# A change to a kernel

A Trainium2 kernel in Tile for eight cores. Each change is traced through the code before it is run; then its result is given, and at the end why.

## The inputs

From the reference program:

~~~python
D_MODEL = 1024
BATCH = 1
SEQ = 128
DEPTH = 1
DEC_BATCH = 1
DEC_SEQ = 1024
PAST_LEN = 128
GRID_W = 64
RWKV_WIDTH = D_MODEL // 2
HEAD_SIZE = 64
RWKV_HEADS = RWKV_WIDTH // HEAD_SIZE
CONV_WIDTH = D_MODEL - RWKV_WIDTH
CONV_GROUPS = 8
DECAY_LORA = 64
AAA_LORA = 64
GATE_LORA = 128
D_FF = 4 * D_MODEL
RWKV_SPLITS = (RWKV_WIDTH, RWKV_WIDTH, RWKV_WIDTH, DECAY_LORA, DECAY_LORA, AAA_LORA, AAA_LORA, GATE_LORA)
RWKV_OFFSETS = [int(o) for o in np.cumsum(RWKV_SPLITS)[:-1]]
RWKV_COLS = int(sum(RWKV_SPLITS))
IN_COLS = RWKV_COLS + 3 * CONV_WIDTH
NORM_EPS = 1e-6
GN_EPS = HEAD_SIZE * 1e-5
kernel_name = "hybrid_rwkv7_shortconv_diffusion_step"
_first_inputs = setup_float32
_narrow_inputs = setup_float32
~~~

The reference program's inputs, by name, type and shape, before any split over the cores:

~~~text
x_prompt: bfloat16 [1, 128, 1024]
x_sample: bfloat16 [1, 1024, 1024]
c: bfloat16 [1, 1024]
state_rwkv_fwd: bfloat16 [1, 1, 8, 64, 64]
state_rwkv_bwd: bfloat16 [1, 1, 8, 64, 64]
c_ctx: bfloat16 [1024]
w_mod: bfloat16 [1, 1024, 6144]
b_mod: bfloat16 [1, 6144]
norm1_g: bfloat16 [1, 1024]
w_in: bfloat16 [1, 1024, 3456]
mu_shift: bfloat16 [1, 1920]
w0_f: bfloat16 [1, 512]
w_w2_f: bfloat16 [1, 64, 512]
w0_b: bfloat16 [1, 512]
w_w2_b: bfloat16 [1, 64, 512]
a0_f: bfloat16 [1, 512]
w_a2_f: bfloat16 [1, 64, 512]
a0_b: bfloat16 [1, 512]
w_a2_b: bfloat16 [1, 64, 512]
w_g2: bfloat16 [1, 128, 512]
k_k: bfloat16 [1, 512]
k_a: bfloat16 [1, 512]
r_k: bfloat16 [1, 8, 64]
ln_x_w: bfloat16 [1, 512]
ln_x_b: bfloat16 [1, 512]
conv_w: bfloat16 [1, 3, 512]
conv_gain: bfloat16 [1, 512]
w_out: bfloat16 [1, 1024, 1024]
norm2_g: bfloat16 [1, 1024]
w_ff1: bfloat16 [1, 1024, 4096]
w_ff2: bfloat16 [1, 4096, 1024]
final_g: bfloat16 [1024]
~~~

## The kernel

This version passes the check below. Parts that the changes do not touch are left out, as marked.

~~~python
import math
import ml_dtypes
import numpy as np
import concourse.bass as bass
import concourse.tile as tile
from concourse import mybir
F32 = mybir.dt.float32
BF = mybir.dt.bfloat16
F16 = mybir.dt.float16
AL = mybir.AluOpType
AF = mybir.ActivationFunctionType
ALL = [list(range(8))]
ES = math.exp(-0.5)
X8 = ("core_a", "core_b", "hbm")
def input_shard_spec():
    spec = {}
    for n in ("w0_f", "w0_b", "a0_f", "a0_b", "k_k", "k_a", "ln_x_w", "ln_x_b"):
        spec[n] = (None, X8)
    for n in ("w_w2_f", "w_w2_b", "w_a2_f", "w_a2_b", "w_g2", "conv_w"):
        spec[n] = (None, None, X8)
    spec["r_k"] = (None, X8, None)
    spec["state_rwkv_fwd"] = (None, None, X8, None, None)
    spec["state_rwkv_bwd"] = (None, None, X8, None, None)
    return spec
def _consts():
    p = np.arange(128)
    q = p % 64
    j = np.arange(64)
    c = np.arange(128)
    parts = {}
    off = 0
    cols = []
    def add(name, a):
        nonlocal off
        a = np.asarray(a, np.float32)
        parts[name] = (off, a.shape[1])
        off += a.shape[1]
        cols.append(a)
    lt = (q[:, None] < j[None, :]).astype(np.float32)
    le = (q[:, None] <= j[None, :]).astype(np.float32)
    gt = (q[:, None] > j[None, :]).astype(np.float32)
    ge = (q[:, None] >= j[None, :]).astype(np.float32)
    same = (p[:, None] // 64 == c[None, :] // 64).astype(np.float32)
    add("id", np.eye(128))
    add("i64", (q[:, None] == j[None, :]))
    add("mk0", np.concatenate([lt, le, lt, le, gt], 1))
    add("mk1", np.concatenate([gt, ge, gt, ge, lt], 1))
    pc, cc = p[:, None], c[None, :]
    add("t0", np.concatenate([same * (pc <= cc), same * (pc < cc), same * (pc > cc)], 1))
    add("t1", np.concatenate([same * (pc >= cc), same * (pc > cc), same * (pc < cc)], 1))
    add("cent", np.eye(128) - same / 64.0)
    add("blk", same / 64.0)
    return np.concatenate(cols, 1).astype(ml_dtypes.bfloat16), parts
def kernel(tc, ins, outs):
    nc = tc.nc
    V, S, P, T = nc.vector, nc.scalar, nc.gpsimd, nc.tensor
    pid = nc.partition_id()
    NT = 9
    TOK = 1152
    GR = [(0, 512), (512, 512), (1024, 128)]
    import contextlib
    es = contextlib.ExitStack()
    with es:
        P0 = es.enter_context(tc.tile_pool(name="p0", bufs=1))
        BIG = es.enter_context(tc.tile_pool(name="big", bufs=1))
        PSC = [contextlib.ExitStack()]
        PSP = [PSC[0].enter_context(tc.tile_pool(name="ps", bufs=8, space=bass.MemoryType.PSUM))]
        def bank(dt=F32, n=512):
            if side[0]:
                return PSP[0].tile([128, n], dt, name="sbank", tag="sbank", bufs=2)
            return PSP[0].tile([128, n], dt, name="bank", tag="bank")
        side = [False]
        def psum_pool(name, bufs):
            PSC[0].close()
            PSC[0] = contextlib.ExitStack()
            PSP[0] = PSC[0].enter_context(tc.tile_pool(name=name, bufs=bufs, space=bass.MemoryType.PSUM))
        def pw(n):
            t = bank()
            for _ in range(n):
                T.matmul(t[:], lhsT=ident, rhs=C[:, 0:512], start=True, stop=True)
        MS = contextlib.ExitStack()
        MS.enter_context(tc.manual_schedule(engines={mybir.EngineType.SP, mybir.EngineType.Pool, mybir.EngineType.PE}))
        warmt = P0.tile([1, 8], F32, name="warmt")
        V.memset(warmt[:], 0.0)
        cs_raw = P0.tile([128, 2, 8], BF, name="cs_raw")
        nc.sync.dma_start(out=cs_raw[:, 0, :], in_=ins["c"][0, :].rearrange("(p j) -> p j", j=8))
        nc.scalar.dma_start(out=cs_raw[:, 1, :], in_=ins["c_ctx"][:].rearrange("(p j) -> p j", j=8))
        S.activation(warmt[:], warmt[:], AF.Tanh)
        x_sb = BIG.tile([128, NT, 1024], BF, name="x_sb", offset=0)
        hT = BIG.tile([128, 8, TOK], BF, name="hT", offset=18432)
        w_in = BIG.tile([128, 8, 480], BF, name="w_in", offset=36864)
        wm1 = BIG.tile([128, 8, 256], BF, name="wm1", offset=44544)
        wm2 = BIG.tile([128, 8, 512], BF, name="wm2", offset=48640)
        wmv = ins["w_mod"][0].rearrange("(p j) n -> p j n", j=8)
        xo = BIG.tile([128, 2, 1024], BF, name="xo", offset=59136)
        nc.sync.dma_start(out=x_sb[:, 8, :], in_=ins["x_prompt"][0])
        nc.sync.dma_start(out=xo[:, 0, :], in_=ins["x_sample"][0, bass.ds(pid * 128, 128), :])
        nc.sync.dma_start(out=wm1[:], in_=wmv[:, :, bass.ds(pid * 256, 256)])
        cnp, cpos = _consts()
        CW = cnp.shape[1]
        ctab = nc.inline_tensor(cnp, name="ctab")
        C = P0.tile([128, CW], BF, name="C")
        nc.sync.dma_start(out=C[:, 0:192], in_=ctab[:, 0:192])
        for i in range(2):
            nc.sync.dma_start(out=x_sb[:, i, :], in_=ins["x_sample"][0, i * 128:(i + 1) * 128, :])
        def cst(n):
            o, w = cpos[n]
            return C[:, o:o + w]
        ident = cst("id")
        NR = 35
        CKK, CKA, CRK, CLW, CLB, CML, CMR, CMV, CCV, CA0, CN2, CCG, CFG = 0, 1, 2, 3, 4, 5, 6, 7, 8, 11, 12, 20, 28
        NR = 36
        prm = P0.tile([NR, 128], BF, name="prm")
        mu = ins["mu_shift"]
        def lds(out, in_):
            nc.sync.dma_start(out=out, in_=in_)
        w0r = P0.tile([1, 128], BF, name="w0r")
        lw = P0.tile([128, 2, 128], BF, name="lw")
        csg = P0.tile([128, 2, 8], F32, name="csg")
        cs = P0.tile([128, 8, 2], BF, name="cs")
        S.activation(csg[:], cs_raw[:], AF.Tanh, scale=0.5)
        V.tensor_scalar(csg[:], csg[:], 0.5, 0.5, AL.mult, AL.add)
        V.tensor_tensor(cs[:].rearrange("p j v -> p v j"), csg[:], cs_raw[:], AL.mult)
        prg = P0.tile([14, 128], BF, name="prg")
        nc.scalar.dma_start(out=prg[8:10], in_=ins["b_mod"][0, bass.ds(pid * 256, 256)].rearrange("(a b) -> a b", b=128))
        nc.scalar.dma_start(out=prg[0:8], in_=ins["norm1_g"][0].rearrange("(a b) -> a b", b=128))
        nc.scalar.dma_start(out=prg[10:14], in_=ins["b_mod"][0, bass.ds(pid * 512 + 2048, 512)].rearrange("(a b) -> a b", b=128))
        pm = bank()
# ... lines 129 to 131 left out
        epsn = P0.tile([128, 3], F32, name="epsn")
# ... lines 133 to 135 left out
        mhalf = P0.tile([128, NT], F32, name="mhalf")
        V.memset(mhalf[:], -0.5)
        ones = P0.tile([128, 384], BF, name="ones")
# ... lines 139 to 141 left out
        row1 = P0.tile([128, 6], F32, name="row1")
        all1 = P0.tile([128, 8, 6], F32, name="all1")
        ss = P0.tile([128, 2], F32, name="ss")
        with tc.tile_pool(name="junk", bufs=1) as JP:
            jk = JP.tile([128, 2, 1024], BF, name="jk")
# ... lines 147 to 152 left out
        g1c = P0.tile([128, 14], F32, name="g1c")
        V.tensor_copy(g1c[:], pgb[:, 0:14])
        V.tensor_tensor(row1[:, 0:4].rearrange("p (b v) -> p b v", v=2), pm[:, 0:4].rearrange("p (b v) -> p b v", v=2),
                        g1c[:, 8:10].unsqueeze(2).to_broadcast([128, 2, 2]), AL.add)
        with tc.collective(replica_groups=ALL, shared_outs=[all1[:]], sems=1) as cc:
            n = cc.remote_dma_broadcast_einops(all1[:], row1[:], remote_sem=cc.sems[0], repeat="R p f -> S p R f")
# ... lines 159 to 162 left out
        V.memset(w_in[:, :, 0:96], 0.0)
        V.tensor_scalar(prm[:], row1[0:NR, 4:5].to_broadcast([NR, 128]), 0.0, None, AL.mult)
        V.tensor_scalar(lw[:], row1[:, 4:5].unsqueeze(2).to_broadcast([128, 2, 128]), 0.0, None, AL.mult)
        for i in range(2, 8):
            nc.sync.dma_start(out=x_sb[:, i, :], in_=ins["x_sample"][0, i * 128:(i + 1) * 128, :])
# ... lines 168 to 172 left out
        def ldp(out, in_):
            P.dma_start(out=out, in_=in_)
# ... lines 175 to 193 left out
        def rsq(out, in_, eps):
            tl = P0.tile([128, 144], F32, name="sqv", bufs=1)
            ps = out.start_partition()
            t = tl[ps:ps + in_.shape[0], 0:in_.shape[1]]
            S.activation(t, in_, AF.Sqrt, bias=eps)
            V.reciprocal(out, t)
        dg_ = BIG.tile([128, NT, 128], BF, name="dg_", offset=56832)
# ... lines 201 to 204 left out
        sh1 = P0.tile([128, 8, 2], F32, name="sh1")
        gs1 = P0.tile([128, 8, 2], F32, name="gs1")
# ... lines 207 to 209 left out
        V.tensor_scalar(gs1[:].rearrange("p (r b) v -> p r (b v)", b=2), all1[:, 4:8, 0:4], 1.0, None, AL.add)
        V.tensor_tensor(gs1[:], gs1[:], g1c[:, 0:8].unsqueeze(2).to_broadcast([128, 8, 2]), AL.mult)
        for i in range(4, 9):
            V.tensor_scalar(dg_[:, i, :], ident, all1[:, i, 4:5] if i < 8 else row1[:, 5:6], 32.0, AL.mult, AL.mult)
        tg = [(0, 4), (4, 4), (8, 1)]
        for gi, (t0, nt) in enumerate(tg):
            for m in range(8):
# ... lines 217 to 219 left out
                if gi == 2:
                    T.matmul(pwu[:, 0:256], lhsT=ident, rhs=x_sb[:, m, 0:256], start=True, stop=True)
                v = 1 if gi == 2 else 0
                o = hT[:, m, t0 * 128:(t0 + nt) * 128]
                if m % 2 == 0:
                    V.tensor_scalar(o, pb[:, 0:nt * 128], gs1[:, m, v:v + 1], sh1[:, m, v:v + 1], AL.mult, AL.add)
                else:
                    S.activation(o, pb[:, 0:nt * 128], AF.Identity, bias=sh1[:, m, v:v + 1], scale=gs1[:, m, v:v + 1])
        wo = P0.tile([128, 8, 1024], BF, name="wo")
        wg2 = P0.tile([128, 64], BF, name="wg2")
        s0r = P0.tile([64, 128], BF, name="s0r")
# ... lines 231 to 241 left out
        pc = P0.tile([128, NR], F32, name="pc")
# ... lines 243 to 245 left out
        def col(i):
            return pc[:, i:i + 1]
        omu = P0.tile([128, 3], F32, name="omu")
        hmu = P0.tile([128, 3], F32, name="hmu")
        V.tensor_scalar(omu[:], pc[:, CML:CML + 3], -1.0, 1.0, AL.mult, AL.add)
        V.tensor_scalar(hmu[:], pc[:, CML:CML + 3], 0.5, None, AL.mult)
        hka = P0.tile([128, 3], F32, name="hka")
# ... lines 253 to 256 left out
        A2 = A2c.enter_context(tc.tile_pool(name="a2", bufs=1))
        def big(name, dt=BF, sh=None, tag=None):
            return A2.tile(sh or [128, TOK], dt, name=name, tag=tag or name)
# ... lines 260 to 264 left out
        def padv(z, np_):
            return (z[np_, 0:1056].rearrange("p (r c) -> p r c", c=66), z[np_, 1056:1186])
        def mixed(c0, M, mi, out, np_, zi, before, after):
            st = stmp[zi]
            zs, zp = padv(zh[zi], np_)
            so = st[np_, 0:1024].rearrange("p (r c) -> p r c", c=64)
            for gi, (t0, n) in enumerate(GR):
# ... lines 272 to 278 left out
                if gi < 2:
# ... lines 280 to 282 left out
                    V.tensor_tensor(so[:, g8, :], zs[:, g8, 0:64], zs[:, g8, 2:66], AL.add)
                else:
                    S.activation(zp[:, 1:129], pb[np_, 0:128], AF.Copy, scale=hmu[np_, mi:mi + 1])
                    V.tensor_tensor(st[np_, 1024:1152], zp[:, 0:128], zp[:, 2:130], AL.add)
# ... lines 287 to 291 left out
        for _ in mixed(0, 96, 0, zl, slice(0, 96), 0, lambda sl, pb, n: None, lambda sl, pb, n: S.activation(zl[0:16, sl], zl[0:16, sl], AF.Tanh)):
# ... lines 293 to 306 left out
        sqk = BIG.tile([128, 512], BF, name="sqk", offset=63232)
        nkk = P0.tile([128, 1], F32, name="nkk")
        V.tensor_scalar(nkk[:], col(CKK), -1.0, None, AL.mult)
        rkcb = P0.tile([128, 1], BF, name="rkcb")
        V.tensor_copy(rkcb[:], col(CRK))
        for _ in mixed(96, 128, 1, rk, slice(0, 128), 1, lambda sl, pb, n: None, lambda sl, pb, n: None):
# ... lines 313 to 316 left out
        nk = P0.tile([128, NT], F32, name="nk")
        nkh = P0.tile([128, 2, NT], BF, name="nkh")
# ... lines 319 to 334 left out
        def kkb(gi):
            i0, nt = rg[gi]
            sl = slice(i0 * 128, (i0 + nt) * 128)
            tl = slice(i0, i0 + nt)
            V.tensor_copy(nkh[:, 0, tl], nk[:, tl])
            V.tensor_tensor(nkh[:, 1, tl], nk[:, tl], nkh[:, 0, tl], AL.subtract)
            pb = bank()
            for k in range(nt):
                for q in range(2):
                    T.matmul(pb[:, k * 128:(k + 1) * 128], lhsT=nkh[:, q, i0 + k:i0 + k + 1].to_broadcast([128, 128]), rhs=ident,
                             start=(q == 0), stop=(q == 1))
            V.tensor_tensor(kkT[:, sl], pb[:, 0:nt * 128], kraw[:, sl], AL.mult)
# ... lines 347 to 350 left out
        KR = big("KR", BF, [128, TOK])
        DR = big("DR", BF, [128, 18, 3, 64])
        kt, be, ke, bee = big("kt"), big("be"), big("ke"), big("bee", tag="stmp1")
        late = {}
        P.memset(DR[:, :, 2, :], 0.0)
        grp_done = set()
        def grp(gi):
            i0, nt = rg[gi]
            n = nt * 128
            EX = big("EX%d" % gi, BF, [128, 4, n], tag="mk%d" % gi)
# ... lines 361 to 367 left out
            for k in range(nt):
                i = i0 + k
                T.matmul(pb[:, k * 128:(k + 1) * 128], lhsT=wl[:, i * 128:(i + 1) * 128], rhs=lw[:, 0, :], start=True, stop=False)
                T.matmul(pb[:, k * 128:(k + 1) * 128], lhsT=ones[0:1, 0:128], rhs=w0r[:], start=False, stop=True)
            S.activation(sw[:, i0:i0 + nt, :], pb[:, 0:n].rearrange("p (a b) -> p a b", b=128), AF.Tanh, scale=0.5)
            V.tensor_scalar(sw[:, i0:i0 + nt, :], sw[:, i0:i0 + nt, :], 0.5, 0.5, AL.mult, AL.add)
# ... lines 374 to 383 left out
            for kind in range(3):
# ... lines 385 to 390 left out
                if kind == 0:
# ... lines 392 to 394 left out
                    V.tensor_tensor(kt[:, sl], kd[:, sl], E2, AL.mult)
                    V.tensor_tensor(DR[:, c0:c1, 1, :], rT[:, sl].rearrange("p (c t) -> p c t", t=64), E1c, AL.mult)
                elif kind == 1:
                    S.activation(E0, pb[:, 0:n], AF.Exp, scale=-ES)
                else:
                    S.activation(Ee, pb[:, 0:n], AF.Exp, scale=-ES)
                yield
# ... lines 402 to 404 left out
            for d in range(2):
                hs = slice(64 * d, 64 * d + 64)
                P.tensor_tensor(DR[hs, c0:c1, 0, :], cst("i64")[hs].unsqueeze(1).to_broadcast([64, c1 - c0, 64]),
                                E1c[hs, :, (63 if d == 0 else 0):(64 if d == 0 else 1)].to_broadcast([64, c1 - c0, 64]), AL.mult)
            grp_done.add(gi)
            yield
            if "pr" not in late:
                late["pr"] = big("pr", tag="stmp0")
            P.tensor_tensor(late["pr"][:, sl], kd[:, sl], rT[:, sl], AL.mult)
        g0 = grp(0)
        next(g0)
        pw(2)
        next(g0)
        next(zv)
        next(g0)
        for _ in range(3):
            pw(3)
            next(g0)
        next(g0)
        V.tensor_copy(wo[:, 0, 0:1], al[:, 0:1])
        w1 = []
        w1v = ins["w_ff1"][0].rearrange("(k p) f -> p k f", p=128)
        send = P0.tile([128, 8, 144], BF, name="send")
        rcv = P0.tile([128, 8, 144], BF, name="rcv")
        HP = [slice(0, 64), slice(64, 128)]
        xT = P0.tile([128, 8, 144], BF, name="xT")
        mod2 = P0.tile([128, 4, 8, 2], F32, name="mod2")
        mexp = P0.tile([128, 4, 8, 144], BF, name="mexp")
        G1 = P0.tile([128, 576], BF, name="G1")
        G2 = P0.tile([128, 576], BF, name="G2")
        def par(ap, i0, nb, h):
            return ap.rearrange("p (i h t) -> p i h t", h=2, t=64)[:, i0:i0 + nb, h, :]
        def side_mod():
            pm2 = bank()
# ... lines 439 to 441 left out
            row2 = P0.tile([128, 4, 2], F32, name="row2")
            V.tensor_tensor(row2[:], pm2[:, 0:8].rearrange("p (b v) -> p b v", v=2), g1c[:, 10:14].unsqueeze(2).to_broadcast([128, 4, 2]), AL.add)
            with tc.collective(replica_groups=ALL, shared_outs=[mod2[:]], sems=1) as cc:
                n = cc.remote_dma_broadcast_einops(mod2[:].rearrange("p q (u b) v -> p (q u) (b v)", b=4), row2[:].rearrange("p b v -> p (b v)"),
# ... lines 446 to 456 left out
            for q in range(4):
                P.tensor_copy(mexp[:, q, :, 0:128], mod2[:, q, :, 0:1].to_broadcast([128, 8, 128]))
                P.tensor_copy(mexp[:, q, :, 128:144], mod2[:, q, :, 1:2].to_broadcast([128, 8, 16]))
            for _ in range(6):
                yield
# ... lines 462 to 469 left out
        def side_v():
# ... lines 471 to 474 left out
            for i in range(NT):
                T.matmul(ps1[:, i * 64:(i + 1) * 64] if i < 8 else ps2[:, 0:64], lhsT=vT[0:64, i * 128:(i + 1) * 128],
                         rhs=cent if i < 8 else ident[0:64, 0:64], start=True, stop=True)
            S.copy(VT[:, 0:8], ps1[:].rearrange("p (i x) -> p i x", x=64))
            S.copy(VT[:, 8], ps2[:, 0:64])
# ... lines 480 to 491 left out
        def side_conv():
# ... lines 493 to 497 left out
            for gi, (t0, n) in enumerate(GR):
# ... lines 499 to 502 left out
                if gi < 2:
                    V.tensor_tensor(us[:, gi * 8:gi * 8 + 8, 1:65], pb[64:128, :].rearrange("p (r c) -> p r c", c=64),
                                    hc[64:128, t0:t0 + n].rearrange("p (r c) -> p r c", c=64), AL.mult)
                else:
                    V.tensor_tensor(up[:, 1:129], pb[64:128, 0:128], hc[64:128, t0:t0 + n], AL.mult)
                yield
            dcv = P0.tile([128, 3, 64], BF, name="dcv")
            for w in range(3):
                V.tensor_scalar(dcv[64:128, w, :], cst("i64")[64:128], pc[64:128, CCV + w:CCV + w + 1], None, AL.mult)
            for gi, (t0, n) in enumerate(GR):
                pb = bank()
                for w in range(3):
                    rhs = us[:, gi * 8:gi * 8 + 8, w:w + 64] if gi < 2 else up[:, w:w + 128]
                    T.matmul(pb[64:128, 0:n], lhsT=dcv[64:128, w, :], rhs=rhs, start=(w == 0), stop=(w == 2))
                if gi < 2:
                    V.tensor_tensor(send[64:128, gi * 4:gi * 4 + 4, 0:128], pb[64:128, :].rearrange("p (r c) -> p r c", c=128),
                                    gb[64:128, t0:t0 + n].rearrange("p (r c) -> p r c", c=128), AL.mult)
                else:
                    V.tensor_tensor(send[64:128, :, 128:144], pb[64:128, 0:128].rearrange("p (r c) -> p r c", c=16),
                                    gb[64:128, t0:t0 + n].rearrange("p (r c) -> p r c", c=16), AL.mult)
                yield
            with tc.collective(replica_groups=ALL, shared_outs=[rcv[64:128]], sems=1) as cc:
                n = cc.remote_dma_broadcast_einops(rcv[64:128], send[64:128], remote_sem=cc.sems[0], rearrange="R p S f -> S p R f")
                cc.wait_inc(cc.sems[0], n, acquire=[rcv[64:128]])
            for j in range(4):
                t = BIG.tile([128, 8, 1024], BF, name="w1_%d" % j, offset=4096 + 16384 * j)
                P.tensor_copy(t[64:128, 0:8:4, 0:1], send[64:128, 0:2, 143:144])
                for k in range(2):
                    nc.sync.dma_start(out=t[:, 4 * k:4 * k + 4], in_=w1v[:, 4 * k:4 * k + 4, j * 1024:(j + 1) * 1024])
                w1.append(t)
            for (i0, nb) in ((8, 1), (0, 8)):
                o0, n = i0 * 64, nb * 64
                sl = slice(o0, o0 + n)
                pbn = bank()
                pgx = bank()
                for h in range(2):
                    T.matmul(pbn[HP[h], 0:n], lhsT=rkcb[:].to_broadcast([128, 64]), rhs=par(late['pr'][:], i0, nb, h), start=True, stop=True)
                    T.matmul(pgx[HP[h], 0:n], lhsT=wg2[:], rhs=par(gl[:], i0, nb, h), start=True, stop=True)
                    V.tensor_tensor(G2[HP[h], sl].rearrange("p (k t) -> p k t", t=64),
                                    pbn[HP[h], 0:n].rearrange("p (k t) -> p k t", t=64), par(vT[0:64, :], i0, nb, h), AL.mult)
                yield
                S.activation(G1[:, sl], pgx[:, 0:n], AF.Copy, scale=col(CLW))
                V.scalar_tensor_tensor(G2[:, sl], G2[:, sl], col(CLB), pgx[:, 0:n], AL.add, AL.mult)
                yield
            for _ in range(4):
                yield
            sq2 = A2.tile([128, 8, 144], BF, name="sq2", tag="rT")
            cr = P0.tile([128, 144], F32, name="cr")
            S.activation(sq2[64:128], rcv[64:128], AF.Square)
            pb = bank()
            for r in range(8):
                T.matmul(pb[:, 0:144], lhsT=ones[64:128, 128:256], rhs=sq2[64:128, r, :], start=(r == 0), stop=(r == 7))
            yield
            rsq(cr[64:128], pb[64:128, 0:144], epsn[64:128, 0:1])
            yield
            for r in range(8):
                V.scalar_tensor_tensor(rcv[64:128, r], rcv[64:128, r], pc[64:128, CCG + r:CCG + r + 1], cr[64:128], AL.mult, AL.mult)
                yield
        MRN = big("MRN", BF, [128, 18, 3, 64])
        MKI = {0: (0, 0), 1: (0, 1), 2: (0, 2), 7: (1, 0), 6: (1, 1), 5: (1, 2), 8: (2, 0), 3: (2, 1), 4: (2, 2)}
        MKT = {}
        def mkv(i):
            a, b = MKI[i]
            if a not in MKT:
                tl = big("MK%d" % a, BF, [128, 4, 512], tag="mk%d" % a) if a < 2 else big("MK2", BF, [128, 4, 512])
                MKT[a] = tl[:].rearrange("p a x -> p (a x)")[:, 0:1920].rearrange("p (i d x) -> p i d x", i=3, d=2)
            return MKT[a][:, b]
        UUL = []
        def UUt():
            if not UUL:
                UUL.append(big("UU", BF, [128, NT, 2, 64], tag="zl"))
            return UUL[0]
        VT = big("VT", BF, [128, NT, 64])
        Sh = big("Sh", BF, [128, 18, 64], tag="e")
        Sf = P0.tile([128, 64], BF, name="Sf")
        cent = cst("cent")[0:64, 0:64]
        V.memset(Sh[0:64, 16, :], 0.0)
        V.memset(Sh[64:128, 17, :], 0.0)
        psum_pool("psw", 5)
        yb01 = PSP[0].tile([128, 512], F32, name="yb", bufs=1)
        YB = [yb01[:, 0:256], yb01[:, 256:512]]
        for yb in (yb01,):
            T.matmul(yb[:], lhsT=DR[:, 0, 2, 0:1].to_broadcast([128, 128]), rhs=C[:, 0:512], start=True, stop=False)
        WPc = contextlib.ExitStack()
        WP = WPc.enter_context(tc.tile_pool(name="wp", bufs=8))
        def cp(eng, o, i_):
            if eng == 0:
                S.copy(o, i_)
            else:
                V.tensor_copy(o, i_)
        def step(d, c, cn):
            dp = slice(64 * d, 64 * d + 64)
            pb = bank()
            T.matmul(pb[dp, 0:64], lhsT=MRN[dp, c, 0, :], rhs=Sh[dp, c, :], start=True, stop=True)
            o = Sf[dp, :] if cn is None else Sh[dp, cn, :]
            V.tensor_tensor(o, pb[dp, 0:64], MRN[dp, c, 2, :], AL.add)
        done = set()
        rr_ = [0]
        fb = [0, 15]
        def unit(i):
            ts_ = slice(i * 128, (i + 1) * 128)
            pt = bank(BF, 1024)
            T.transpose(pt[:, 0:128], KR[:, ts_], ident)
            T.transpose(pt[:, 128:256], ke[:, ts_], ident)
            T.transpose(pt[:, 256:384], bee[:, ts_], ident)
            TM = WP.tile([128, 512], BF, name="TM", bufs=5)
            S.copy(TM[:, 0:384], pt[:, 0:384])
            yield
            SN = WP.tile([128, 2, 3, 64], BF, name="SN")
            pgs = [bank(), bank()]
            for q in range(5):
                for d, h in ((0, 0), (1, 1), (0, 1), (1, 0)):
                    hp, ds_ = HP[h], HP[d]
                    tt = slice(i * 128 + 64 * h, i * 128 + 64 * h + 64)
                    lh = (be, be, kt, kt, KR)[q][ds_, tt]
                    rh = (KR[ds_, tt], DR[ds_, 2 * i + h, 1, :], KR[ds_, tt], DR[ds_, 2 * i + h, 1, :], be[ds_, tt])[q]
                    T.matmul(pgs[d][hp, 64 * q:64 * q + 64], lhsT=lh, rhs=rh, start=True, stop=True)
            for d in range(2):
                V.tensor_tensor(mkv(i)[:, d, :], pgs[d][:, 0:320], cst("mk%d" % d), AL.mult)
            yield
            V.tensor_tensor(SN[:, :, 2, :], mkv(i)[:, :, 0:64], cst("i64").unsqueeze(1).to_broadcast([128, 2, 64]), AL.add)
            px = bank()
            for d in range(2):
                for q in range(2):
                    for hp in HP:
                        A_, B_ = mkv(i)[hp, d, 0:64], mkv(i)[hp, d, 256:320]
                        T.matmul(px[hp, d * 128 + 64 * q:d * 128 + 64 * q + 64], lhsT=B_ if q else A_, rhs=A_ if q else B_, start=True, stop=True)
            cp(0, SN[:, :, 0:2, :], px[:, 0:256].rearrange("p (d a x) -> p d a x", d=2, a=2))
            rr_[0] += 1
            yield
            cur = SN
            for rd in range(2, 7):
                px = bank()
                for d in range(2):
                    o0 = d * 192
                    for q in range(3):
                        for hp in HP:
                            N_, X_ = cur[hp, d, 0, :], cur[hp, d, 1:3, :]
                            if q == 0 and rd < 6:
                                T.matmul(px[hp, o0:o0 + 64], lhsT=cur[hp, d, 1, :], rhs=N_, start=True, stop=True)
                            if q == 1 and rd < 5:
                                T.matmul(px[hp, o0 + 64:o0 + 192], lhsT=N_, rhs=X_, start=True, stop=False)
                            elif q == 1:
                                T.matmul(px[hp, o0 + 128:o0 + 192], lhsT=N_, rhs=cur[hp, d, 2, :], start=True, stop=False)
                            if q == 2:
                                T.matmul(px[hp, o0 + 128:o0 + 192], lhsT=ident[hp, hp], rhs=cur[hp, d, 2, :], start=False, stop=True)
                nxt = WP.tile([128, 2, 3, 64], BF, name="SN")
                pv = px[:, 0:384].rearrange("p (d a x) -> p d a x", d=2, a=3)
                if rd < 5:
                    cp(1 if rd == 3 else 0, nxt[:], pv)
                elif rd == 5:
                    cp(0, nxt[:, :, 0:3:2, :], pv[:, :, 0:3:2, :])
                else:
                    cp(1, nxt[:, :, 2, :], pv[:, :, 2, :])
                rr_[0] += 1
# ... lines 658 to 670 left out
            Wt = WP.tile([128, 2, 64], BF, name="Wt", bufs=5)
            pwv = pw[:, 0:256].rearrange("p (d a x) -> p d a x", d=2, a=2)
            S.copy(Wt[:], pwv[:, :, 0, :])
            S.copy(UUt()[:, i], pwv[:, :, 1, :])
            yield
            pr3 = [bank(), bank()]
            for q in range(4):
                for h, d in ((0, 0), (1, 1), (0, 1), (1, 0)):
                    hp, dp = HP[h], HP[d]
                    W = Wt[hp, d, :]
                    kec = TM[hp, 128 + 64 * d:192 + 64 * d]
                    bec = TM[hp, 256 + 64 * d:320 + 64 * d]
                    lh = (W, W, kec, bec)[q]
                    rh = (bec, mkv(i)[hp, d, 64:128], VT[hp, i, :], UUt()[hp, i, d, :])[q]
                    o = min(q, 2) * 64
                    T.matmul(pr3[h][dp, o:o + 64], lhsT=lh, rhs=rh, start=(q < 3), stop=(q != 2))
            for h in range(2):
                V.tensor_tensor(MRN[:, 2 * i + h, :, :], pr3[h][:, 0:192].rearrange("p (a x) -> p a x", a=3), DR[:, 2 * i + h, :, :], AL.add)
            done.update((2 * i, 2 * i + 1))
            yield
            if i == 8:
                YB.append(bank())
                step(0, 16, 17)
                step(1, 17, 16)
                yield
                step(0, 17, None)
                step(1, 16, None)
                yield
            ylocal(i)
            yield
            if i == 8:
                yfin(8)
        slot = {8: (2, 0)}
        for k, i in enumerate((2, 3, 4, 5)):
            slot[i] = (0, k)
        for k, i in enumerate((0, 1, 6, 7)):
            slot[i] = (1, k)
        left = [4, 4, 1]
        ydone = set()
        yn = []
        YZ = [big("yz0", sh=[128, 1186], tag="zh0"), big("yz1", sh=[128, 1186], tag="zh1"), big("yz2", tag="b")]
        yloc = set()
        def ylocal(i):
            yloc.add(i)
            g, k = slot[i]
            for d in range(2):
                for q in range(2):
                    for hp in HP:
                        o = YB[g][hp, k * 64:k * 64 + 64]
                        lh = (VT[hp, i, :], UUt()[hp, i, d, :])[q]
                        rh = (mkv(i)[hp, d, 192:256], mkv(i)[hp, d, 64:128])[q]
                        T.matmul(o, lhsT=lh, rhs=rh, start=(d == 0 and q == 0 and g == 2), stop=False)
        def yfin(i):
            g, k = slot[i]
            for h in range(2):
                T.matmul(YB[g][HP[h], k * 64:k * 64 + 64], lhsT=Sh[:, 2 * i + h, :], rhs=MRN[:, 2 * i + h, 1, :],
                         start=False, stop=(g == 2 or left[0] + left[1] == 1))
            left[g] -= 1
            if left[g] == 0:
                yn.append(ynorm(g))
        def ynorm(g):
            nb = (4, 4, 1)[g]
            n = nb * 64
            yo_ = (0, 256, 512)[g]
            sqd = YZ[0][:, yo_:yo_ + 256]
            dg = YZ[1][:, yo_:yo_ + 256]
            rbx = YZ[2][:, yo_:yo_ + 256]
            src = YB[g]
            if g == 2:
                S.copy(rbx[:, 0:n], src[:, 0:n])
                yield
                src = bank()
                T.matmul(src[:, 0:n], lhsT=cst("cent"), rhs=rbx[:, 0:n], start=True, stop=True)
            parts = (((2, 4, 0),), ((0, 2, 0), (6, 2, 2)), ((8, 1, 0),))[g]
            S.activation(sqd[:, 0:n], src[:, 0:n], AF.Square)
            for (i0, m, k0) in parts:
                V.tensor_tensor(dg[:, k0 * 64:(k0 + m) * 64], src[:, k0 * 64:(k0 + m) * 64], G1[:, i0 * 64:(i0 + m) * 64], AL.mult)
            yield
            pv = bank()
            for k in range(nb):
                T.matmul(pv[0:64, 2 * k:2 * k + 2], lhsT=sqd[:, k * 64:k * 64 + 64], rhs=cst("blk")[:, 0:128:64], start=True, stop=True)
            yr = P0.tile([64, 2 * nb], BF, name="yr%d" % g)
            with nc.allow_low_precision("the factors multiply bf16 values"):
                rsq(yr[:], pv[0:64, 0:2 * nb], epsn[0:64, 2:3])
            yield
            pv = bank()
            for k in range(nb):
                for h in range(2):
                    T.matmul(pv[HP[h], k * 64:k * 64 + 64], lhsT=yr[:, 2 * k + h:2 * k + h + 1].to_broadcast([64, 64]),
                             rhs=ident[0:64, 0:64], start=True, stop=True)
            V.tensor_tensor(dg[:, 0:n], dg[:, 0:n], pv[:, 0:n], AL.mult)
            for (i0, m, k0) in parts:
                sl = slice(i0 * 64, (i0 + m) * 64)
                dl = slice(k0 * 64, (k0 + m) * 64)
                for h in range(2):
                    hp = HP[h]
                    if i0 < 8:
                        V.tensor_tensor(send[0:64, i0:i0 + m, 64 * h:64 * h + 64], dg[hp, dl].rearrange("p (k t) -> p k t", t=64),
                                        G2[hp, sl].rearrange("p (k t) -> p k t", t=64), AL.add)
                    else:
                        V.tensor_tensor(send[0:64, 4 * h:4 * h + 4, 128:144], dg[hp, dl].rearrange("p (k t) -> p k t", t=16),
                                        G2[hp, sl].rearrange("p (k t) -> p k t", t=16), AL.add)
        PX = big("PX", BF, [128, 6, 192], tag="d")
        def prefix():
            for e in range(5):
                pb = bank()
                for d in range(2):
                    dp = HP[d]
                    c = 10 + e if d == 0 else 5 - e
                    src = e - 1 if d == 0 else 5 - e
                    if e == 0:
                        T.matmul(pb[dp, 64:128], lhsT=MRN[dp, c, 0, :], rhs=ident[dp, dp], start=True, stop=True)
                    else:
                        T.matmul(pb[dp, 0:128], lhsT=MRN[dp, c, 0, :], rhs=PX[dp, src, 0:128], start=True, stop=True)
                        T.matmul(pb[dp, 128:192], lhsT=PX[dp, src, 64:128], rhs=MRN[dp, c, 0, :], start=True, stop=True)
                for d in range(2):
                    dp = HP[d]
                    c = 10 + e if d == 0 else 5 - e
                    dst = e if d == 0 else 4 - e
                    if e == 0:
                        V.tensor_copy(PX[dp, dst, 0:64], MRN[dp, c, 2, :])
                        S.copy(PX[dp, dst, 64:128], pb[dp, 64:128])
                        V.tensor_copy(PX[dp, dst, 128:192], MRN[dp, c, 0, :])
                    else:
                        V.tensor_tensor(PX[dp, dst, 0:64], pb[dp, 0:64], MRN[dp, c, 2, :], AL.add)
                        S.copy(PX[dp, dst, 64:192], pb[dp, 64:192])
                yield
            pfx[0] = True
        pfx = [False]
        def chain():
            px = prefix()
            todo = [3, 4]
            while todo:
                n0 = len(todo)
                if fb[0] in done and fb[0] < 10:
                    step(0, fb[0], fb[0] + 1)
                    fb[0] += 1
                if fb[1] in done and fb[1] > 5:
                    step(1, fb[1], fb[1] - 1)
                    fb[1] -= 1
                if not pfx[0] and all(c in done for c in (0, 2, 4, 10, 12, 14)):
                    next(px, None)
                yield
                for i in list(todo):
                    if i in yloc and fb[0] >= 2 * i + 1 and fb[1] <= 2 * i and fb[0] == 10 and fb[1] == 5:
                        todo.remove(i)
                        if len(todo) == 0:
                            break
                if not todo:
                    break
            while not pfx[0]:
                next(px, None)
                yield
            pbs = [bank(), bank()]
            for d in range(2):
                dp = HP[d]
                for e in range(5):
                    T.matmul(pbs[d][dp, e * 64:e * 64 + 64], lhsT=PX[dp, e, 128:192], rhs=Sh[dp, 10 if d == 0 else 5, :], start=True, stop=True)
            for d in range(2):
                dp = HP[d]
                o = 11 if d == 0 else 0
                V.tensor_tensor(Sh[dp, o:o + 5, :], pbs[d][dp, 0:320].rearrange("p (e x) -> p e x", x=64), PX[dp, 0:5, 0:64], AL.add)
            yfin(3)
            yfin(4)
            for i in (2, 5, 1, 6, 0, 7):
                yfin(i)
        grp_of = {i: g for g, (i0, nt) in enumerate(rg) for i in range(i0, i0 + nt)}
        queue = [0, 1, 7, 6, 2, 5, 8, 3, 4]
        live = []
        sides = [[side_v(), grp(1), grp(2), grp(3), side_conv()], [side_mod()]]
        ch = chain()
        tick = 0
        def adv(gens):
            for g in list(gens):
                if next(g, 1) == 1:
                    gens.remove(g)
        while queue or live:
            if queue and len(live) < 4 and tick % 3 == 0 and grp_of[queue[0]] in grp_done:
                live.append(unit(queue.pop(0)))
            tick += 1
            adv(live)
            side[0] = True
            next(ch, None)
            adv(yn)
            for sd in sides:
                if sd and next(sd[0], 1) == 1:
                    sd.pop(0)
            side[0] = False
        for sd in sides:
            for g in sd:
                print("late side", g)
                for _ in g:
                    next(ch, None)
        for _ in ch:
            adv(yn)
        while yn:
            adv(yn)
        pwu1 = bank()
        for _ in range(8):
            T.matmul(pwu1[:], lhsT=ident, rhs=C[:, 0:512], start=True, stop=True)
        pst = bank(BF, 1024)
        T.transpose(pst[0:64, 0:128], Sf[:], ident)
        srow = P0.tile([64, 128], BF, name="srow")
        V.tensor_copy(srow[:], pst[0:64, 0:128])
        WPc.close()
        A2c.close()
        psum_pool("ps2", 8)
        B = es.enter_context(tc.tile_pool(name="b", bufs=1))
        with tc.collective(replica_groups=ALL, shared_outs=[rcv[0:64]], sems=1) as cc:
            n = cc.remote_dma_broadcast_einops(rcv[0:64], send[0:64], remote_sem=cc.sems[0], rearrange="R p S f -> S p R f")
            cc.wait_inc(cc.sems[0], n, acquire=[rcv[0:64]])
        w2 = []
        w2v = ins["w_ff2"][0].rearrange("(k p) d -> p k d", p=128)
        for j in range(4):
            t = B.tile([128, 32, 256], BF, name="w2_%d" % j)
            nc.sync.dma_start(out=t[:], in_=w2v[:, :, j * 256:(j + 1) * 256])
            w2.append(t)
        sall = B.tile([64, 8, 128], BF, name="sall")
        with tc.collective(replica_groups=ALL, shared_outs=[sall[:]], sems=1) as cc:
            n = cc.remote_dma_broadcast_einops(sall[:], srow[:], remote_sem=cc.sems[0], repeat="R p f -> S p R f")
            cc.wait_inc(cc.sems[0], n, acquire=[sall[:]])
        nc.sync.dma_start(out=outs[2][0, 0].rearrange("h i j -> i h j"), in_=sall[:, :, 0:64])
        nc.sync.dma_start(out=outs[3][0, 0].rearrange("h i j -> i h j"), in_=sall[:, :, 64:128])
        MG = [(0, 3), (3, 3), (6, 2)]
        x2 = B.tile([128, 8, 144], BF, name="x2")
        x2a = B.tile([128, 8, 144], BF, name="x2a", tag="x2a")
        sq = B.tile([128, 8, 144], BF, name="sq")
        def resid(dst, base, q, lhs_of, rhs_of, nk, after):
            for (m0, nm_) in MG:
                ms = slice(m0, m0 + nm_)
                pb = bank()
                for mm in range(nm_):
                    for k in range(nk):
                        T.matmul(pb[:, mm * 144:(mm + 1) * 144], lhsT=lhs_of(k, m0 + mm), rhs=rhs_of(k), start=(k == 0), stop=(k == nk - 1))
                tmp = B.tile([128, 3, 144], BF, name="tmp%d" % q, bufs=2, tag="tmpa")
                V.tensor_tensor(tmp[:, 0:nm_], pb[:, 0:nm_ * 144].rearrange("p (m t) -> p m t", t=144), mexp[:, q, ms], AL.mult)
                V.tensor_tensor(dst[:, ms], tmp[:, 0:nm_], base[:, ms], AL.add)
                S.activation(sq[:, ms], dst[:, ms], AF.Square)
                after(m0, nm_, ms)
        def rstd(nm):
            pb = bank()
            for m in range(8):
                T.matmul(pb[:, 0:1], lhsT=sq[:, m, 0:128], rhs=ones[:, 256:257], start=(m == 0), stop=(m == 7))
            for m in range(8):
                T.matmul(pb[0:16, 1:2], lhsT=sq[:, m, 128:144], rhs=ones[:, 256:257], start=(m == 0), stop=(m == 7))
            rr = B.tile([128, 2], F32, name="rr" + nm)
            rsq(rr[:, 0:1], pb[:, 0:1], epsn[:, 0:1])
            rsq(rr[0:16, 1:2], pb[0:16, 1:2], epsn[0:16, 0:1])
            return rr
        def after2(m0, nm_, ms):
            V.tensor_tensor(x2a[:, ms], x2[:, ms], mexp[:, 2, ms], AL.mult)
# ... lines 922 to 925 left out
        rb = B.tile([128, 144], BF, name="rb")
# ... lines 927 to 929 left out
        for _ in range(8):
            T.matmul(pwu2[:], lhsT=ident, rhs=C[:, 0:512], start=True, stop=True)
        h2 = B.tile([128, 8, 144], BF, name="h2", tag="h2")
        for (m0, nm_) in ((0, 2), (2, 6)):
            ms = slice(m0, m0 + nm_)
            V.tensor_tensor(h2[:, ms], x2a[:, ms], rb[:].unsqueeze(1).to_broadcast([128, nm_, 144]), AL.mult)
            V.tensor_tensor(h2[:, ms], h2[:, ms], mexp[:, 1, ms], AL.add)
        f1 = B.tile([128, 32, 144], BF, name="f1")
        m = 0
        while m < 32:
# ... lines 940 to 947 left out
            rl = B.tile([128, 3, 144], BF, name="rl", bufs=2)
# ... lines 949 to 951 left out
        x3 = B.tile([128, 8, 144], BF, name="x3", tag="h2")
        x3g = B.tile([128, 8, 144], BF, name="x3g", tag="x2a")
        ptk = bank(BF, 1024)
        ptp = bank(BF, 1024)
        def after3(m0, nm_, ms):
            V.tensor_tensor(x3g[:, ms], x3[:, ms], pc[:, CFG + m0:CFG + m0 + nm_].unsqueeze(2).to_broadcast([128, nm_, 144]), AL.mult)
            for m in range(m0, m0 + nm_):
                T.transpose(ptk[:, m * 128:(m + 1) * 128], x3g[:, m, 0:128], ident)
                T.transpose(ptp[0:16, m * 128:(m + 1) * 128], x3g[:, m, 128:144], ident)
        resid(x3, x2, 3, lambda k, m: w2[m // 2][:, k, (m % 2) * 128:(m % 2) * 128 + 128], lambda k: f1[:, k, :], 32, after3)
        rr3 = rstd("3")
        ysb = BIG.tile([128, 1024], BF, name="ysb", offset=32768)
        yps = BIG.tile([16, 1024], BF, name="yps", offset=34816)
# ... lines 965 to 968 left out
        yall = BIG.tile([128, 8, 1024], BF, name="yall", offset=0)
        ypall = BIG.tile([16, 8, 1024], BF, name="ypall", offset=16384)
# ... lines 971 to 976 left out
        for q in range(4):
            (nc.sync if q % 2 else nc.scalar).dma_start(
                out=outs[1][0, q * 256:(q + 1) * 256, :].rearrange("(r p) d -> p r d", p=128), in_=yall[:, 2 * q:2 * q + 2, :])
        PSC[0].close()
~~~

## The check

Each version is built for the chip and then run in the instruction-level simulator with its race detector on. The run must end, and the outputs must be finite and agree with the reference within bounds. A version can fail by a data race, a semaphore race, a deadlock, NaN or inf, wrong values, a read of memory that it has not written, or a refusal by the build. The simulator fills memory that was never written with NaN and refuses most reads of bytes that still belong to an earlier tile. Tile gives a tile its slot at its first write; tiles of one tag take their slots in the order in which the code first writes them, while other ready work may be reordered; a deadlock over slots is found when the kernel is built. The race detector takes semaphore waits and drains, with what follows from them, as order. Queue order serves between TensorE's matmuls and transposes, except in the row-tile case below; on another engine it does not order a compute instruction's write after an earlier compute instruction's read, whatever the distance. It also counts as data races, when nothing orders them, two engines on one PSUM bank and 32-partition quadrant, reads included; two matmuls from different row tiles of one tiling mode into one bank and quadrant; and two Pool instructions in which different Q7 cores both read or both write the same 16 partitions, the cores being counted from each operand's start partition. A wait on an engine's compute instruction covers its earlier compute instructions. Most reads of SBUF or PSUM bytes last written under another tensor's name are refused, padding included.

## Change 1, to the kernel above

~~~diff
--- before.py
+++ after.py
@@ -66,10 +66,7 @@
         PSC = [contextlib.ExitStack()]
         PSP = [PSC[0].enter_context(tc.tile_pool(name="ps", bufs=8, space=bass.MemoryType.PSUM))]
         def bank(dt=F32, n=512):
-            if side[0]:
-                return PSP[0].tile([128, n], dt, name="sbank", tag="sbank", bufs=2)
             return PSP[0].tile([128, n], dt, name="bank", tag="bank")
-        side = [False]
         def psum_pool(name, bufs):
             PSC[0].close()
             PSC[0] = contextlib.ExitStack()
@@ -578,10 +575,12 @@
         cent = cst("cent")[0:64, 0:64]
         V.memset(Sh[0:64, 16, :], 0.0)
         V.memset(Sh[64:128, 17, :], 0.0)
-        psum_pool("psw", 5)
-        yb01 = PSP[0].tile([128, 512], F32, name="yb", bufs=1)
-        YB = [yb01[:, 0:256], yb01[:, 256:512]]
-        for yb in (yb01,):
+        psum_pool("psw", 6)
+        YB = [PSP[0].tile([128, 512], F32, name="yb%d" % g, bufs=1) for g in range(2)]
+        def warm(n):
+            for _ in range(n if left[0] else 0):
+                T.matmul(YB[0][:, 256:512], lhsT=DR[:, 0, 2, 0:1].to_broadcast([128, 128]), rhs=C[:, 0:256], start=False, stop=False)
+        for yb in YB:
             T.matmul(yb[:], lhsT=DR[:, 0, 2, 0:1].to_broadcast([128, 128]), rhs=C[:, 0:512], start=True, stop=False)
         WPc = contextlib.ExitStack()
         WP = WPc.enter_context(tc.tile_pool(name="wp", bufs=8))
@@ -724,7 +723,7 @@
             g, k = slot[i]
             for h in range(2):
                 T.matmul(YB[g][HP[h], k * 64:k * 64 + 64], lhsT=Sh[:, 2 * i + h, :], rhs=MRN[:, 2 * i + h, 1, :],
-                         start=False, stop=(g == 2 or left[0] + left[1] == 1))
+                         start=False, stop=(left[g] == 1))
             left[g] -= 1
             if left[g] == 0:
                 yn.append(ynorm(g))
@@ -849,13 +848,12 @@
                 live.append(unit(queue.pop(0)))
             tick += 1
             adv(live)
-            side[0] = True
             next(ch, None)
             adv(yn)
             for sd in sides:
-                if sd and next(sd[0], 1) == 1:
-                    sd.pop(0)
-            side[0] = False
+                for _ in range(2 if sd is sides[0] and len(grp_done) < 4 else 1):
+                    if sd and next(sd[0], 1) == 1:
+                        sd.pop(0)
         for sd in sides:
             for g in sd:
                 print("late side", g)
~~~

### Trace

1. The diff, hunk by hunk.
 - `bank()` loses the `side[0]` branch, so tag `sbank` (2 bufs) goes, and `side = [False]` with it.
 - `psum_pool("psw", 6)` replaces 5. `YB` becomes two whole tiles, `yb0` and `yb1`, instead of halves of `yb01`. `warm(n)` is defined, and the zeroing matmul runs on each tile.
 - `yfin` takes `stop=(left[g] == 1)`.
 - The main loop drops the `side[0]` settings. `sides[0]` gets two `next` calls per tick while `len(grp_done) < 4`.

2. PSUM space. Before: 5 `bank` + 2 `sbank` + 1 `yb` = 8 banks. After: 6 `bank` + `yb0` + `yb1` = 8. The Trainium skill's PSUM page gives 8 banks of 2 KiB per partition. A [128,512] F32 tile is 2048 bytes and `bank(BF, 1024)` is also 2048, so every tile is one bank. The sum fits exactly. Do the two tiles share one tag of `bufs=1`? They carry different names, and `w2_%d` in pool `B` (`bufs=1`, four tiles alive through one variable `t`) shows that tags follow names. They get separate slots.

3. Zeroing. `T.matmul(yb[:], lhsT=DR[:, 0, 2, 0:1].to_broadcast([128, 128]), rhs=C[:, 0:512], start=True, stop=False)` now runs twice. The stationary operand comes from `P.memset(DR[:, :, 2, :], 0.0)`, written before, and `C[:, 0:512]` is the operand used before. Each run covers 128 partitions x 512 columns of its own bank, so data become 0 and written-bits are set in all four quadrants. No element of `yb0` or `yb1` is left unwritten.

4. Accumulation. `ylocal(0)`: g=1, k=0, columns 0:64 of `yb1`, `start=False` since g is not 2, so it adds to 0. `ylocal(5)`: g=0, k=3, columns 192:256 of `yb0`. `ylocal(7)`: g=1, k=3, the same columns of `yb1`. `ylocal(8)`: g=2, start only at d=0, q=0, one per half of the partitions, which lie in different quadrants, so neither clears the other's bits. No second `start=True` reaches `yb0` or `yb1`.

5. Stop flags. The chain calls `yfin` on 3, 4, then 2, 5, 1, 6, 0, 7. `left[0]` is 4 at unit 3 and 1 at unit 5, where `stop=True`. `left[1]` is 1 at unit 7. For g=2 `left[2]` is 1 at unit 8, so stop stays True there. Both h matmuls see the value before the decrement. Does a read come before the stop? `yn.append(ynorm(g))` only creates the generator, and `adv(yn)` runs after the chain step that issued all these calls. Reads follow the final stop of their own bank.

6. Reads of YB. `ynorm` takes `src = YB[g]` and `src[:, 0:n]` with n=256 for g<2. The tile is 512 wide, so the slice is legal and holds k=0..3. `YB.append(bank())` still lands at index 2. Engines reading `yb0` no longer meet PE writes of group 1 in the same bank.

7. `warm`. It names `left`, bound later, and would write `YB[0][:, 256:512]`. No added line calls it, and the unchanged code had no such name. It emits nothing.

8. Slots under one tag. Could a side tile starve the units? Worst holder: `YB[2]`, first written in `ylocal(8)`, written again by PE in `yfin(8)` one tick later. Between these come the units behind it (3 and 4, at most two banks each at `pgs` or `pr3`), the chain (two `step` banks plus one `prefix` bank) and the side (two banks, `pbn` and `pgx`): up to 4+3+2 = 9 tiles, more than 6. Were slots dealt strictly in turn, the seventh would wait for `YB[2]`, whose last PE write stands behind it. Slots come from a pool of free ones, however, so `YB[2]` keeps one and the others circulate through five.

9. Do those other five always come free? `step`: V adds from `pb` at once. `prefix`: V and S read. `pgs`: V mask. `pr3`: V add. `pgx` is read after a yield, but by S and V (`S.activation(G1...)`, `V.scalar_tensor_tensor`), which are not under manual order and need only `pgx`, G2 and `pc`. No later PE instruction stands before any of these reads. Two banks written together, such as `pbs`, need two of five. No slot cycle appears in the printed lines; banks within the left-out parts of `grp` and `side_mod` cannot be counted.

10. Reuse across row tiles. A slot formerly of the side now passes to units. Every 64-row tile shown (`pgs`, `px`, `pr3`, `pb` of `step` and `pbs` among them) is read by V or S before release, so the next PE write follows that read. No unread row-tiled bank is recycled.

11. Faster sides. Trips: `side_v`, `grp(1)`, `grp(2)`, `grp(3)` advance two steps per tick; on exhaustion the first `next` pops, and `if sd` guards an empty list. After `grp_done.add(3)` the rate returns to one, so at most one extra step follows. Relative order within `sides[0]` is unchanged, so `late["pr"]` still precedes `side_conv`.

12. Units start earlier through `grp_of[queue[0]] in grp_done`. Could unit 8 reach `ynorm(2)` before G1 and G2 are written? Unit 8 is seventh in the queue; starts are at least 3 ticks apart, so it starts no sooner than tick 18, and its body has more than ten yields, giving about tick 30 or later. The groups now end in roughly half the earlier ticks; `side_conv` reaches `(8, 1)` after six conv yields and two more finish it, near tick 20 to 25. The margin does not shrink in kind. VT from `side_v` is also written earlier against the first `pr3`.

13. Overlays. MK1 takes tag `mk1` from `EX1`; unit 7's mask comes after its group is done, and `grp` after its final yield touches only `kd`, `rT` and `pr`. `w1_j` overlays `hT` and `wm2`: `side_mod` starts at the first tick at its old rate, while `w1` is written after six conv steps. The new orders move the producers in `sides[0]` earlier. `side_mod` and `side_conv` collectives are issued in one order on all cores.

14. Weighing. No certain fault was met. The riskiest new access is the shared `bank` tag with `YB[2]` held over a tick; allocation from free slots with V and S readers closes it. The second is the doubled accumulator bank, closed by the zeroing loop `for yb in YB`. The forecast is that the version passes, with residual doubt over a slot deadlock through left-out lines.

Verdict before the run: it passes the check (chance of passing: 71 in 100).

### Result

The version passed the check.

## Why change 1 passed

A near version deadlocked:

~~~text
concourse.bass_interp.DeadlockException: Deadlock detected!
Tile sbank_2588 (needed by I-2589, InstMatmult from kernel.py::751) is waiting for a slot of tag 'sbank' (without tag= or offset=, a tile's tag is its name) of pool 'psw' (bufs=1); all of that tag's slots are held by sbank_2568.
If the tiles on a line above must be live at the same time, raise bufs= for their tag or give some of them another tag.
Core 0, ins I-2592, InstActivation from kernel.py::198 deadlocked waiting for instruction I-2589, InstMatmult from kernel.py::751 to complete in instruction I-2592
[cut]
~~~

From that version to this one:

~~~diff
--- before.py
+++ after.py
@@ -67,8 +67,5 @@
         PSP = [PSC[0].enter_context(tc.tile_pool(name="ps", bufs=8, space=bass.MemoryType.PSUM))]
         def bank(dt=F32, n=512):
-            if side[0]:
-                return PSP[0].tile([128, n], dt, name="sbank", tag="sbank", bufs=1)
             return PSP[0].tile([128, n], dt, name="bank", tag="bank")
-        side = [False]
         def psum_pool(name, bufs):
             PSC[0].close()
@@ -580,7 +577,9 @@
         V.memset(Sh[64:128, 17, :], 0.0)
         psum_pool("psw", 6)
-        yb01 = PSP[0].tile([128, 512], F32, name="yb", bufs=1)
-        YB = [yb01[:, 0:256], yb01[:, 256:512]]
-        for yb in (yb01,):
+        YB = [PSP[0].tile([128, 512], F32, name="yb%d" % g, bufs=1) for g in range(2)]
+        def warm(n):
+            for _ in range(n if left[0] else 0):
+                T.matmul(YB[0][:, 256:512], lhsT=DR[:, 0, 2, 0:1].to_broadcast([128, 128]), rhs=C[:, 0:256], start=False, stop=False)
+        for yb in YB:
             T.matmul(yb[:], lhsT=DR[:, 0, 2, 0:1].to_broadcast([128, 128]), rhs=C[:, 0:512], start=True, stop=False)
         WPc = contextlib.ExitStack()
@@ -725,5 +724,5 @@
             for h in range(2):
                 T.matmul(YB[g][HP[h], k * 64:k * 64 + 64], lhsT=Sh[:, 2 * i + h, :], rhs=MRN[:, 2 * i + h, 1, :],
-                         start=False, stop=(g == 2 or left[0] + left[1] == 1))
+                         start=False, stop=(left[g] == 1))
             left[g] -= 1
             if left[g] == 0:
@@ -850,11 +849,10 @@
             tick += 1
             adv(live)
-            side[0] = True
             next(ch, None)
             adv(yn)
             for sd in sides:
-                if sd and next(sd[0], 1) == 1:
-                    sd.pop(0)
-            side[0] = False
+                for _ in range(2 if sd is sides[0] and len(grp_done) < 4 else 1):
+                    if sd and next(sd[0], 1) == 1:
+                        sd.pop(0)
         for sd in sides:
             for g in sd:
~~~

The place most likely to break was slots of PSUM. The near version spent its eight banks as 6 `bank`, 1 `sbank` and 1 `yb`. Everything built while `side[0]` was True, meaning the chain, `adv(yn)` and the sides, shared that single `sbank` slot.

In the message, I-2589 needs sbank_2588 and all slots are held by sbank_2568. The ids fit `ynorm(2)`: one matmul I-2589 (nb = 1), then the tiles `yr` and `sqv`, then the Sqrt of `rsq`, I-2592. Line 751, counted on from the printed markers, is the matmul into the first `pv = bank()` of `ynorm`, so that is the blocked tile. The holder may be `src = bank()` of the same generator or a tile of the sides such as `pgx`, which is read only after a yield; the message gives neither its line nor the reader that was stuck.

In this version `bank()` has one return, so these tiles draw on six `bank` slots with the units. `YB` has two banks of its own, and 6 + 1 + 1 = 8. A tile that stays held, such as `YB[2]` or `src`, leaves others free. The original kernel gave `sbank` two slots, and it passed.

Accumulation stays right because `for yb in YB` zeroes each bank with `start=True`, and each group's last `yfin` stops it. The deciding rule, that a tile waits until a slot of its tag is free, comes from the message.

On a chip. No chip run of this version is shown, and a pass in the simulator leaves that open.

The trace in hindsight. Steps 8 and 9 decided it: six shared slots, long holders counted, and readers on S and V that need no later PE instruction. The recounts hold: 6 + 2 = 8 banks, 4+3+2 = 9 tiles, `left[0]` 1 at unit 5, `left[1]` 1 at unit 7, unit 8 seventh and no sooner than tick 18.

Step 12 rests partly on left-out lines and a guess: about eight yields of `unit` before `ynorm(2)` are printed, so "more than ten" needs unseen ones, and "near tick 20 to 25" is an estimate. Step 9 names its uncounted banks in `grp` and `side_mod`, but neither it nor step 8 goes through `src` and `pv` of `ynorm`, and the near version stuck at such a `pv`. The pass settles the doubt over a slot deadlock, and G1 and G2 being ready, for this build and simulator.

To carry over. When PSUM tags are merged or split within eight banks, count for each tag the tiles live at once across all interleaved generators, above all those held over a yield, against that tag's slots.
